# A change to a kernel

A Trainium2 kernel in raw Bass. Each change is traced through the code before it is run; then its result is given, and at the end why.

## The inputs

From the reference program:

~~~python
D_MODEL = 1024
BATCH = 1
SEQ = 1024
DEPTH = 1
DEC_BATCH = 8
DEC_SEQ = 8
PAST_LEN = 256
PAGE_SIZE = 128
ATT_WIDTH = D_MODEL // 2
SSM_WIDTH = D_MODEL - ATT_WIDTH
HEAD_DIM = 64
V_DIM = 2 * HEAD_DIM
N_HEADS = ATT_WIDTH // V_DIM
SSM_GROUP = 16
N_SSM_GROUPS = SSM_WIDTH // SSM_GROUP
SSM_STATE = 64
N_EXPERTS = 16
N_EXPERT_GROUPS = 4
EXPERTS_PER_GROUP = N_EXPERTS // N_EXPERT_GROUPS
TOP_K = 2
D_EXPERT = 512
Q_BLOCK = 128
DN_ALPHA = (2 * DEPTH) ** 0.25
DN_BETA = (8 * DEPTH) ** -0.25
LN_EPS = 1e-5
RMS_EPS = 1e-5
kernel_name = "hymba_s5_diffattn_moe_deepnorm_step"
~~~

The reference program's inputs, by name, type and shape:

~~~text
x_prompt: float32 [1, 1024, 1024]
x_sample: float32 [8, 8, 1024]
cache_k: float32 [1, 20, 128, 4, 128]
cache_v: float32 [1, 20, 128, 4, 128]
state_ssm_re: float32 [1, 8, 32, 64]
state_ssm_im: float32 [1, 8, 32, 64]
page_table: int32 [8, 2]
w_in: float32 [1, 1024, 2048]
w_out: float32 [1, 1024, 1024]
ln1_g: float32 [1, 1024]
ln1_b: float32 [1, 1024]
ln2_g: float32 [1, 1024]
ln2_b: float32 [1, 1024]
lambda_q1: float32 [1, 64]
lambda_k1: float32 [1, 64]
lambda_q2: float32 [1, 64]
lambda_k2: float32 [1, 64]
subln_g: float32 [1, 128]
ssm_lambda_re: float32 [1, 32, 64]
ssm_lambda_im: float32 [1, 32, 64]
ssm_log_dt: float32 [1, 32]
ssm_b_re: float32 [1, 32, 64, 16]
ssm_b_im: float32 [1, 32, 64, 16]
ssm_c_re: float32 [1, 32, 16, 64]
ssm_c_im: float32 [1, 32, 16, 64]
ssm_d: float32 [1, 512]
ssm_w_glu: float32 [1, 512, 512]
ssm_b_glu: float32 [1, 512]
router_w: float32 [1024, 16]
router_bias: float32 [16]
moe_w_gate: float32 [1, 16, 1024, 512]
moe_w_up: float32 [1, 16, 1024, 512]
moe_w_down: float32 [1, 16, 512, 1024]
~~~

## The kernel

This version passes the check below. Parts that the changes do not touch are left out, as marked.

~~~python
from contextlib import ExitStack
import numpy as np
import concourse.bass as bass
from concourse import mybir
F32 = mybir.dt.float32
I32 = mybir.dt.int32
F32R = mybir.dt.float32r
ALU = mybir.AluOpType
ACT = mybir.ActivationFunctionType
AX = mybir.AxisListType
P = 128
D = 1024
KD = D // P
SEQ = 1024
NB_DEC, T_DEC = 8, 8
NS = NB_DEC * T_DEC
N = SEQ + NS
QB = SEQ // P
NBLK = QB + 1
H = 4
# ... lines 21 to 23 left out
NPG = 2
PAST = NPG * PAGE
NPOOL = 20
L = 8
CH = SEQ // L
NC = CH + 1 + NB_DEC
G, GC, ST = 32, 16, 64
PR = G // 2
E, EG = 16, 4
FE = 512
KF = FE // P
NEG = -1.0e30
# ... lines 36 to 38 left out
SLOTB = 128
NSB = (2 * N) // SLOTB + E + 3
USED_PAIRS = (2 * N) // SLOTB // 2
WCOLS = KD * FE * 2 + KF * D
GATE_AT, UP_AT, DOWN_AT = 0, KD * FE, 2 * KD * FE
# ... lines 44 to 47 left out
def rows(b):
    return P if b < QB else NS
# ... lines 50 to 53 left out
    def sem(name):
        taken.append(nc.alloc_semaphore(name))
        return taken[-1]
# ... lines 57 to 59 left out
        self.eng, self.sem, self.n = eng, sem, 0
# ... lines 61 to 65 left out
def attend(nc, io, s):
    steps = [(h, i) for h in range(H) for i in (range(QB) if h % 2 == 0 else range(QB - 1, -1, -1))]
    with ExitStack() as c:
        sb = lambda n, sh, dt=F32: c.enter_context(nc.sbuf_tensor(n, sh, dt))
        sem = semaphores(nc, c)
        biases = sb("bias", [P, H - 1, SEQ])
        bias = [s.bias0] + [biases[:, h, :] for h in range(H - 1)]
# ... lines 73 to 92 left out
        with nc.Block() as block:
# ... lines 94 to 213 left out
            def square(act, n):
# ... lines 215 to 218 left out
                nc.scalar.activation(sq[:, :], s.o[:, i, h * P:(h + 1) * P], ACT.Square,
                                     accum_out=s.ss[:, i, h:h + 1]).then_inc(squared, 1)
            @block.scalar
            def _(act):
                def exps(n):
# ... lines 224 to 227 left out
                    for j in range(2):
                        act.wait_ge(biased, 2 * n + j + 1)
                        nc.scalar.activation(Ex[n % 2][j][:, 0:nk], S[n % 2][j][:, 0:nk], ACT.Exp,
                                             scale=-1.0, bias=nm[:, n, j:j + 1], accum_out=l[:, n, j:j + 1]).then_inc(exped, 1)
# ... lines 232 to 253 left out
def sample(nc, io, s):
    KC = PAST + NS
    STEP = NPG * NS + T_DEC
    with ExitStack() as c:
        sb = lambda n, sh, dt=F32: c.enter_context(nc.sbuf_tensor(n, sh, dt))
        sem = semaphores(nc, c)
# ... lines 260 to 278 left out
        def keys_of(h, b, n):
            at = halves[h % 2][b // 4] + b % 4 * PAST
            return s.raw[:, at:at + n * PAST]
        sq = keys_of(0, 0, 1)[0:NS, 0:P]
        def own_page(k, b, j):
            at = b * (NPG * NS) + j * NS
            return own[k][:, at:at + NS]
        with nc.Block() as block:
# ... lines 287 to 299 left out
            def _(pe):
# ... lines 301 to 324 left out
                def values(h0):
# ... lines 326 to 331 left out
                    for b in range(NB_DEC):
                        for j in range(NPG):
                            done = b == NB_DEC - 1 and j == NPG - 1
# ... lines 335 to 354 left out
            def _(dve):
# ... lines 356 to 363 left out
                def scale(h):
# ... lines 365 to 402 left out
            def _(act):
# ... lines 404 to 409 left out
                def exp(h):
                    act.wait_ge(m["negated"], h + 1)
                    nc.scalar.activation(Ex[h % 2][:, :], Ex[h % 2][:, :], ACT.Exp, bias=st[:, h, 1:2],
                                         accum_out=st[:, h, 2:3]).then_inc(m["exped"], 1)
# ... lines 414 to 421 left out
                for h in range(H):
# ... lines 423 to 425 left out
                    nc.scalar.activation(sq, s.o[0:NS, QB, h * P:(h + 1) * P], ACT.Square,
                                         accum_out=s.ss[0:NS, QB, h:h + 1]).then_inc(m["squared"], 1)
def own_columns(qm, r, h, e, j):
    at = (h * NB_DEC + e) * NS + j * T_DEC
# ... lines 430 to 435 left out
def wide(ap, n):
    return ap.unsqueeze(2).to_broadcast([ap.shape[0], ap.shape[1], n])
def mid(ap, n):
    return ap.unsqueeze(1).to_broadcast([ap.shape[0], n, ap.shape[1]])
# ... lines 440 to 451 left out
def project_scan(nc, io, s):
# ... lines 453 to 476 left out
    with ExitStack() as c:
        sb = lambda n, sh, dt=F32: c.enter_context(nc.sbuf_tensor(n, sh, dt))
        sem = semaphores(nc, c)
# ... lines 480 to 500 left out
        th, kk, rr, ra = (shared[:, 256 + 2 * PR * n:256 + 2 * PR * (n + 1)].rearrange("p (z q) -> p z q", z=2)
# ... lines 502 to 527 left out
        (par_in, e_ready, h_in, us_in, g_sent, out_sent, seq, cseq, dts, angles, exps, absd, sines, zeroed,
         a_ready, b_ready, negated, ca_ready, k_made, k_kept, vt_made, vt_kept, u_made, u_kept, us_made, us_kept, t_made,
         t_kept, v_made, v_kept, hs_ready, y_made, squared, cubed, tanhed, gelued) = (sem("sc_" + n) for n in (
# ... lines 531 to 538 left out
        def load_chunk(eng, n):
            g, k = divmod(n, KD)
            eng.dma_start(raw[:, n % RING, :], wv[:, k, w_at[g]:w_at[g] + W]).then_inc(w_in[n % RING], 16)
        with nc.Block() as block:
            @block.sync
            def _(sp):
                def load_x(b):
# ... lines 546 to 549 left out
                    sp.dma_start(xn[b % 2][0:rows(b), :], src).then_inc(x_in[b % 2], 16)
# ... lines 551 to 642 left out
            def _(pe):
# ... lines 644 to 654 left out
                def tile(i):
# ... lines 656 to 667 left out
                    for k in range(KD):
                        if i == 0 or group_of[i - 1] != g:
                            pe.wait_ge(w_split, KD * g + k + 1)
                        def ops(a, b):
# ... lines 672 to 675 left out
                            at, n, m = spans[kind[2]]
# ... lines 677 to 738 left out
                def outputs(k):
                    pe.wait_ge(hs_ready, k + 1)
                    pe.wait_ge(ca_ready, k + 1)
                    for q in range(QP):
                        for step in range(3):
                            for p in range(2):
# ... lines 745 to 751 left out
                                if q % 2 and step == 2:
                                    last.then_inc(y_made, 1)
# ... lines 754 to 765 left out
            def _(pool):
# ... lines 767 to 772 left out
                def powers_of_c(k):
# ... lines 774 to 785 left out
                    pool.sem_inc(ca_ready, 1)
                def rotations(k):
# ... lines 788 to 805 left out
                    pool.sem_inc(e_ready, 1)
                for k in range(NQ):
# ... lines 808 to 812 left out
                    pool.sem_inc(negated, 1)
# ... lines 814 to 816 left out
                    else:
                        pool.wait_ge(y_made, 4 * k)
# ... lines 819 to 822 left out
            def _(dve):
# ... lines 824 to 848 left out
                def angles_of_a():
# ... lines 850 to 863 left out
                    dve.sem_inc(absd, 1)
                def factors():
# ... lines 866 to 870 left out
                    dve.sem_inc(a_ready, 1)
# ... lines 872 to 893 left out
                def powers_of_b(k, some):
                    q = slice(QP * k, QP * k + QP)
                    bre, bim = quarter_parts(qp[k % 2])[0:2]
                    for b in some:
# ... lines 898 to 905 left out
                        if b == 0:
                            dve.sem_inc(b_ready, 1)
# ... lines 908 to 923 left out
                def states(k):
# ... lines 925 to 946 left out
                    dve.sem_inc(hs_ready, 1)
                def gelu(k):
# ... lines 949 to 951 left out
                    for j in range(4):
                        dve.wait_ge(tanhed, 4 * k + j + 1)
# ... lines 954 to 988 left out
            def _(act):
# ... lines 990 to 1054 left out
                def gelu(k):
                    for j in range(4):
                        act.wait_ge(y_made, 4 * k + j + 1)
                        nc.scalar.activation(ty[:, ycols(j), :], ybank(j), ACT.Square, scale=0.044715 ** 0.5) \
                            .then_inc(squared, 1)
                    for j in range(4):
                        act.wait_ge(cubed, 4 * k + j + 1)
                        nc.scalar.activation(ty[:, ycols(j), :], ty[:, ycols(j), :], ACT.Tanh, scale=0.7978845608028654) \
                            .then_inc(tanhed, 1)
# ... lines 1064 to 1067 left out
                for i in range(len(tiles)):
# ... lines 1069 to 1073 left out
                    if i == 2:
                        act.wait_ge(angles, 1)
                        nc.scalar.activation(mg[:, 0, :], ld[:, :], ACT.Exp).then_inc(exps, 1)
                        nc.scalar.activation(mg[:, 1, :], ld[:, :], ACT.Exp, scale=float(L)).then_inc(exps, 1)
# ... lines 1078 to 1106 left out
def mix(nc, io, s):
# ... lines 1108 to 1110 left out
    with ExitStack() as c:
        sb = lambda n, sh, dt=F32: c.enter_context(nc.sbuf_tensor(n, sh, dt))
        sem = semaphores(nc, c)
# ... lines 1114 to 1119 left out
        gcol = sb("gcol", [P, 1])
# ... lines 1121 to 1149 left out
        with nc.Block() as block:
            @block.sync
            def _(sp):
                sp.dma_start(gcol[:, :], io["subln_g"].rearrange("o v -> v o")).then_inc(g_in, 16)
# ... lines 1154 to 1165 left out
                sp.dma_start(s.count[:, :], io["c_count"]).then_inc(route_in, 16)
                sp.dma_start(lg[:, :], io["ln1_g"].to_broadcast([P, D])).then_inc(l_in, 16)
                sp.dma_start(lb[:, :], io["ln1_b"].to_broadcast([P, D])).then_inc(l_in, 16)
# ... lines 1169 to 1172 left out
                sp.dma_start(s.x1d[N:N + SLOTB, D:ROW], nul[:, 0:E]).then_inc(pad_sent, 16)
                sp.wait_ge(scaled, NBLK)
                sp.dma_start(s.raw[:, slice(*PIECES[0])], expert_weights(io, 0, 0)).then_inc(first_in, 16)
                sp.wait_ge(o_turned, NBLK)
                sp.wait_ge(z_made, len(glu))
                sp.wait_ge(pad_sent, 48)
                sp.dma_start(s.raw[:, slice(*PIECES[1])], expert_weights(io, 0, 1)).then_inc(first_in, 16)
                for b in range(NBLK):
                    r = rows(b)
                    sp.wait_ge(normed, b + 1)
                    for dst in (s.x1d, s.acc):
                        sp.dma_start(dst[b * P:b * P + r, 0:D], rr[b % 2][0:r, :]).then_inc(x_out[b % 2], 16)
                    if b + 2 < NBLK:
# ... lines 1186 to 1188 left out
                        sp.dma_start(xn[b % 2][0:rows(b + 2), :], src).then_inc(x_in[b % 2], 16)
# ... lines 1190 to 1194 left out
            def _(pe):
# ... lines 1196 to 1204 left out
                for i, (k, n) in enumerate(glu):
                    if i >= 4:
                        pe.wait_ge(tanhed, i - 3)
# ... lines 1208 to 1211 left out
                    last.then_inc(z_made, 1)
                    if i < NBLK:
                        turn_o(i)
                pe.wait_ge(tanhed, len(glu))
# ... lines 1216 to 1269 left out
            def _(dve):
# ... lines 1271 to 1279 left out
                def low_a(b, p):
# ... lines 1281 to 1286 left out
                    else:
                        dst, high = (part[:, 3 + p, 0:r].rearrange("p (n t) -> p n t", t=L) for part in (lo, hi))
# ... lines 1289 to 1299 left out
                for i, (k, n) in enumerate(glu):
                    a, m = spans[n]
                    dve.wait_ge(tanhed, i + 1)
# ... lines 1303 to 1306 left out
                    if i < KD:
                        dve.wait_ge(w_high, i + 1)
                        nc.vector.tensor_tensor(wo[1][:, i, :], rr[i % 2][:, :], wo[0][:, i, :].bitcast(F32),
                                                ALU.subtract).then_inc(w_split, 1)
# ... lines 1311 to 1318 left out
                nc.vector.memset(s.lgt[:, QB, :], 0.0).then_inc(lgt_zeroed, 1)
                dve.wait_ge(l_in, 32)
                for b in range(NBLK):
# ... lines 1322 to 1333 left out
                    def root(ap, b=b):
                        dve.sem_inc(var_ready, 1)
# ... lines 1336 to 1342 left out
            def _(act):
                def keep_o(b):
                    r = rows(b)
                    act.wait_ge(o_turned, b + 1)
                    nc.scalar.activation(s.aT[:, :, b * P:b * P + r],
                                         bk[4 + b % 2][:, :].rearrange("p (h t) -> p h t", h=H)[:, :, 0:r],
                                         ACT.Copy, scale=gcol[:, 0:1]).then_inc(o_kept, 1)
# ... lines 1350 to 1365 left out
                for i, (k, n) in enumerate(glu):
                    a, m = spans[n]
                    act.wait_ge(z_made, i + 1)
                    if i >= 2:
                        act.wait_ge(s_made, i - 1)
                    nc.scalar.activation(tg[i % 2][:, 0:m], bk[i % 4][:, 0:m], ACT.Tanh, bias=bh[:, k:k + 1], scale=0.25) \
                        .then_inc(tanhed, 1)
# ... lines 1373 to 1376 left out
                    if i < KD:
                        act.wait_ge(wo_in[i % 2], 16 * (i // 2 + 1))
                        nc.scalar.activation(wo[0][:, i, :], rr[i % 2][:, :], ACT.Copy).then_inc(w_high, 1)
# ... lines 1380 to 1387 left out
                def keep_logits(b):
# ... lines 1389 to 1392 left out
                    func, scale = (ACT.Copy, 1.0) if b < QB - 1 else (ACT.Tanh, 0.5)
                    nc.scalar.activation(s.lgt[0:r, b, :], bk[6 + b % 2][0:r, 0:E], func, scale=scale).then_inc(l_kept, 1)
                for b in range(NBLK):
# ... lines 1396 to 1401 left out
                    if b == QB:
                        act.wait_ge(l_kept, QB - 1)
# ... lines 1404 to 1421 left out
def route(nc, io, s):
    with ExitStack() as c:
        sb = lambda n, sh, dt=F32: c.enter_context(nc.sbuf_tensor(n, sh, dt))
        sem = semaphores(nc, c)
        rb, before, tok, count = s.rb, s.before, s.tok, s.count
# ... lines 1427 to 1438 left out
        top, over, half = (sb("r_" + n, [1, 1]) for n in "top over half".split())
# ... lines 1440 to 1454 left out
        with nc.Block() as block:
            @block.sync
            def _(sp):
                sp.wait_ge(gates_ready, 1)
                rows_of = s.x1d[0:SEQ, D:ROW].rearrange("(b p) e -> p b e", p=P)
                sp.dma_start(rows_of, gate[:, 0:QB, :]).then_inc(gates_sent, 16)
                sp.dma_start(s.x1d[SEQ:N, D:ROW], gate[0:NS, QB, :]).then_inc(gates_sent, 16)
                sp.wait_ge(gates_sent, 32)
            @block.scalar
            def _(act):
                for i in range(2):
                    for n in range(4):
                        at = quarter(i, n)
# ... lines 1468 to 1470 left out
                act.dma_start(s.raw[:, slice(*PIECES[2])], expert_weights(io, e, 2)).then_inc(s.down_in, 16)
            @block.gpsimd
            def _(pool):
# ... lines 1474 to 1476 left out
                for j in range(2):
                    nc.gpsimd.indirect_dma_start(s.xg[j][:, :], None, s.x1d,
                                                 bass.IndirectOffsetOnAxis(ap=s.held[:, j:j + 1], axis=0)) \
                        .then_inc(s.gathered[j], 16)
# ... lines 1481 to 1500 left out
            def _(dve):
# ... lines 1502 to 1532 left out
                dve.sem_inc(m_ready, 1)
# ... lines 1534 to 1540 left out
                tt(A(gate), A(gate), wide(ws[:, :], E), ALU.mult).then_inc(gates_ready, 1)
# ... lines 1542 to 1563 left out
                tt(A(holds), A(hot), wide(tok[:, :], WIDE), ALU.mult).then_inc(holds_ready, 1)
                for some in parts:
                    tt(same[:, some, :], mid(count[:, :], some.stop - some.start), wide(flat(place)[:, some], P),
                       ALU.is_equal).then_inc(same_ready, 1)
                dve.wait_ge(placed, 1)
                ch(ts(padded[:, :], held[:, 0:NSB + 1], 0.0, pad_row[:, 0:1], ALU.is_equal, ALU.mult))
                stt(s.held[:, 0:NSB + 1], held[:, 0:NSB + 1], -1.0, padded[:, :], ALU.add, ALU.add).then_inc(held_ready, 1)
                ch(ts(ne[:, :], nb[0:1, :], 0.0, None, ALU.is_gt))
                ts(far[:, :], ne[:, :], -FAR, FAR, ALU.mult, ALU.add)
                nc.vector.tensor_reduce(top[:, :], ne[:, :], AX.X, ALU.add)
                ch(nc.vector.tensor_tensor_scan(w0[:, :], ones[0:1, 0:E], ne[:, :], 0.0, ALU.mult, ALU.add))
                tt(far[:, :], far[:, :], end[0:1, :], ALU.add)
                ch(ts(w0[:, :], w0[:, :], ne[:, 0:1], None, ALU.subtract))
                tt(A(past), wide(count[0:1, 0:NSB + 1], E), mid(far[:, :], NSB + 1), ALU.is_ge)
                ch(tt(among[:, :, :], wide(count[0:1, 0:E], E), mid(w0[:, :], E), ALU.is_gt))
                nc.vector.tensor_reduce(eb[:, :], A(past), AX.X, ALU.add)
                ts(over[:, :], top[:, :], 1.0, None, ALU.add)
                ch(nc.vector.tensor_reduce(es[:, :], among[:, :, :], AX.X, ALU.add))
                ch(ts(eb[:, :], eb[:, :], 1.0, top[:, :], ALU.add, ALU.min))
                ts(s.order[:, :], es[:, :], E - 1.0, None, ALU.min).then_inc(ordered, 1)
                nc.vector.tensor_copy(s.wtab[:, 1, :], eb[:, :])
                ts(s.wtab[:, 0, :], eb[:, :], 1.0, ne[:, 0:1], ALU.add, ALU.subtract)
                nc.vector.memset(new[:, 0:1], 1.0)
                ts(early_on[:, :], eb[:, :], top[:, :], None, ALU.is_lt)
                ts(half[:, :], end[0:1, E - 1:E], 0.5, -0.25, ALU.mult, ALU.add)
                ch(tt(new[:, 1:], eb[:, 1:], eb[:, 0:NSB], ALU.subtract))
                nc.vector.tensor_copy(s.wtab[:, 2, :], new[:, :])
                ts(es[:, :], count[0:1, 0:E], ne[:, 0:1], over[:, 0:1], ALU.add, ALU.min)
                tt(s.wtab[:, 3, :], new[:, :], early_on[:, :], ALU.mult)
                ch(ts(half[:, :], half[:, :], MAGIC, None, ALU.add))
                ts(s.split_by[:, :], es[:, :], 4.0, None, ALU.mult)
                ch(ts(half[:, :], half[:, :], MAGIC, None, ALU.subtract))
                ch(ts(s.more_pairs[:, 0:1], half[:, :], 1.0, None, ALU.subtract))
TOGETHER = ((0,), (1,), (2, 3), (4, 5), (6, 7, 8))
ACT_STATS = (2, 3, 4, 5, 6, 7)
def expert_weights(io, e, i):
    v = io[("moe_w_gate", "moe_w_up", "moe_w_down")[i]][0].rearrange("e (p k) f -> e p (k f)", p=P)
    return v[bass.ds(e, 1), :, :].rearrange("o p n -> p (o n)")
def experts(nc, io, s):
    with ExitStack() as c:
        sb = lambda n, sh, dt=F32: c.enter_context(nc.sbuf_tensor(n, sh, dt))
        sem = semaphores(nc, c)
        whi, wlo = s.whi, sb("wlo", [P, WCOLS], F32R)
        idxc, xg, gathered = s.idxc, s.xg, s.gathered
        xs = [[sb(f"exs{j}{i}", [P, D], F32R) if i + j else s.x_hi for i in range(2)] for j in range(2)]
        hs = [[sb(f"ehs{j}{i}", [P, FE], F32R) for i in range(2)] for j in range(2)]
        yb = [sb(f"eyb{j}", [P, D]) for j in range(2)]
        th = [sb(f"eth{j}", [P, FE]) for j in range(2)]
        hh = [sb(f"ehh{j}", [P, FE]) for j in range(2)]
        idxs, gcol = sb("idxs", [P, 1], I32), sb("egate", [P, 1])
# ... lines 1614 to 1623 stand in the diff
         y_made, y_kept) = (sem("ex_" + n) for n in "idx_kept x_split g_made gu_made tanhed halfway "
                            "act_done h_turned h_kept h_split y_made y_kept".split())
        hi_made = [sem(f"ex_hi{i}") for i in range(3)]
        lo_made = [sem(f"ex_lo{i}") for i in range(3)]
        w_in = [sem(f"ex_w{i}") for i in range(2)] + [s.down_in]
        again = sem("ex_again")
        z = [s.raw[:, b * D:(b + 1) * D] for b in range(NBLK)]
        cst, mv = sb("cst", [P, 2, 6]), sb("cmv", [P, NBLK, 5])
        warm = sb("warm", [P, 1])
        mean, var, rstd, part = (mv[:, :, k] for k in range(4))
# ... lines 1634 to 1640 stand in the diff
                block(2 * bb + 1, 1, bb + 2)
                block(2 * bb + 2, 0, bb + 2)
# ... lines 1643 to 1650 stand in the diff
        def entry(eng, row, b, lo, hi):
            return eng.value_load(s.wtab[0:1, row, bass.ds(b, 1)], min_val=lo, max_val=hi)
        with nc.Block() as block:
            @block.sync
            def _(sp):
                for i in range(2):
                    sp.sem_inc(w_in[i], 16)
                sp.dma_start(s.lg2[:, :], io["ln2_g"].to_broadcast([P, D])).then_inc(l_in, 16)
                sp.dma_start(s.lb2[:, :], io["ln2_b"].to_broadcast([P, D])).then_inc(l_in, 16)
                with sp.Fori(1, E) as r:
                    e = sp.value_load(s.order[0:1, bass.ds(r, 1)], min_val=0, max_val=E - 1)
                    free = sp.value_load(s.split_by[0:1, bass.ds(r, 1)], min_val=4, max_val=4 * E + 4)
                    for i in range(2):
                        sp.wait_ge(w_in[i], 16 * r)
                        sp.wait_ge(lo_made[i], free)
                        sp.dma_start(s.raw[:, slice(*PIECES[i])], expert_weights(io, e, i)).then_inc(w_in[i], 16)
# ... lines 1667 to 1675 stand in the diff
                    r = rows(b)
                    sp.wait_ge(biased, b + 1)
                    dst = io["y_prompt"][0, b * P:(b + 1) * P, :] if b < QB else io["y_sample"].rearrange("b t d -> (b t) d")
                    sp.dma_start(dst, z[b][0:r, :]).then_inc(o_out, 16)
                sp.wait_ge(o_out, 16 * NBLK)
            @block.gpsimd
            def _(pool):
                def gather(b, j):
                    nc.gpsimd.tensor_copy(idxc[j][:, :], s.held[:, bass.ds(b, 1)]).then_inc(idx_kept, 1)
                    pool.wait_ge(idx_kept, b + 1)
                    pool.sem_inc(gather_next, 1)
                    pool.wait_ge(idx_kept, 1)
# ... lines 1688 to 1700 stand in the diff
                    nc.gpsimd.indirect_dma_start(s.acc, bass.IndirectOffsetOnAxis(ap=idxs[:, 0:1], axis=0),
                                                 yb[j][:, :], None, compute_op=ALU.add).then_inc(added, 16)
                pool.sem_inc(idx_kept, 2)
                def block_(b, j, loads):
                    r = entry(pool, 1, b, 1, E)
                    e = pool.value_load(s.order[0:1, bass.ds(r - 1, 1)], min_val=0, max_val=E - 1)
                    pool.wait_ge(x_turned, b + 1)
                    nc.gpsimd.tensor_copy(s.slot_gate[:, bass.ds(b, 1)], xg[j][:, bass.ds(D + e, 1)]).then_inc(gate_kept, 1)
                    pool.wait_ge(gate_kept, b + 1)
# ... lines 1710 to 1721 stand in the diff
                    pe.wait_ge(gathered[j], 16 * loads)
                    xv = xg[j][:, 0:D].rearrange("t (p k) -> t k p", k=KD)
                    for k in range(KD):
                        last = pe.transpose(psX[:, k * P:(k + 1) * P], xv[:, k, :], s.ident[:, :])
                    last.then_inc(x_turned, 1)
                def product(out, x, steps, at, wait_for=None):
                    for k in range(steps):
                        if wait_for is not None and k % (steps // 4) == 0:
                            wait_for(k // (steps // 4))
                        hi, lo = (part[:, k * P:(k + 1) * P] for part in x)
                        w_hi, w_lo = (part[:, at(k):at(k) + 512] for part in (whi, wlo))
                        pe.matmul(out, hi, w_hi, start=(k == 0), stop=False)
                        pe.matmul(out, hi, w_lo, start=False, stop=False)
                        last = pe.matmul(out, lo, w_hi, start=False, stop=(k == steps - 1))
                    return last
                def gate_up(b, j):
                    done = 4 * entry(pe, 1, b, 1, E) + 1
                    pe.wait_ge(x_split, b + 1)
                    if from_block(b, 1):
                        pe.wait_ge(act_done, b)
                    product(psG[:, :], xs[j], KD, lambda k: GATE_AT + k * FE,
                            lambda c: pe.wait_ge(lo_made[0], done + c)).then_inc(g_made, 1)
                    product(psU[:, :], xs[j], KD, lambda k: UP_AT + k * FE,
                            lambda c: pe.wait_ge(lo_made[1], done + c)).then_inc(gu_made, 1)
                def turn_h(b, j):
                    pe.wait_ge(act_done, b + 1)
                    if from_block(b, 1):
                        pe.wait_ge(h_split, b)
                    hv = hh[j][:, :].rearrange("t (p k) -> t k p", k=KF)
                    for k in range(KF):
                        last = pe.transpose(psH[:, k * P:(k + 1) * P], hv[:, k, :], s.ident[:, :])
                    last.then_inc(h_turned, 1)
                def down(b, j):
                    done = 4 * entry(pe, 1, b, 1, E) + 1
                    pe.wait_ge(h_split, b + 1)
                    if from_block(b, 1):
                        pe.wait_ge(y_kept, b)
                    for half in range(2):
                        last = product(psY[:, half * 512:half * 512 + 512], hs[j], KF,
                                       lambda k: DOWN_AT + k * D + half * 512,
                                       (lambda c: pe.wait_ge(lo_made[2], done + c)) if half == 0 else None)
                    last.then_inc(y_made, 1)
                def block_(b, j, loads):
                    gate_up(b, j)
                    pe.wait_ge(x_split, b + 1)
                    turn_x(b + 1, 1 - j, loads)
                    if from_block(b, 1):
                        down(b - 1, 1 - j)
                    turn_h(b, j)
# ... lines 1771 to 1778 stand in the diff
                    act.wait_ge(w_in[i], 16 * entry(act, 0, b, 1, E))
                    if after is not None:
                        act.wait_ge(*after)
                    for c in range(4):
                        at = quarter(i, c)
                        nc.scalar.activation(whi[:, at], s.raw[:, at], ACT.Copy).then_inc(hi_made[i], 1)
                def keep_x(b, j):
                    act.wait_ge(x_turned, b + 1)
                    if from_block(b, 2):
                        act.wait_ge(gu_made, b - 1)
                    nc.scalar.activation(xs[j][0][:, :], psX[:, :], ACT.Copy).then_inc(x_kept, 1)
                def keep_h(b, j):
                    act.wait_ge(h_turned, b + 1)
                    if from_block(b, 2):
                        act.wait_ge(y_made, b - 1)
                    nc.scalar.activation(hs[j][0][:, :], psH[:, :], ACT.Copy).then_inc(h_kept, 1)
                def keep_y(b, j):
                    act.wait_ge(y_made, b + 1)
                    act.wait_ge(slots_kept, 2 * b + 2)
                    nc.scalar.activation(yb[j][:, :], psY[:, :], ACT.Copy, scale=gcol[:, 0:1]).then_inc(y_kept, 1)
                def load_down(r):
                    e = act.value_load(s.order[0:1, bass.ds(r, 1)], min_val=0, max_val=E - 1)
                    act.dma_start(s.raw[:, slice(*PIECES[2])], expert_weights(io, e, 2)).then_inc(w_in[2], 16)
                for i in range(3):
                    act.sem_inc(hi_made[i], 4)
                with act.If(entry(act, 0, 0, 1, E) > 1):
                    for i in range(2):
                        act.wait_ge(w_in[i], 32)
                        for c in range(4):
                            at = quarter(i, c)
                            nc.scalar.activation(whi[:, at], s.raw[:, at], ACT.Copy).then_inc(again, 1)
                    act.wait_ge(again, 8)
                    act.wait_ge(w_in[2], 16)
                    load_down(1)
                for i in range(2):
                    act.sem_inc(hi_made[i], 4)
                keep_x(0, 0)
                def block_(b, j, loads):
                    new = entry(act, 2, b + 1, 0, 1)
                    with act.If(new > 0):
                        high(b + 1, 0, (g_made, b + 1))
                    act.wait_ge(g_made, b + 1)
                    if from_block(b, 2):
                        act.wait_ge(act_done, b - 1)
                    nc.scalar.activation(th[j][:, :], psG[:, :], ACT.Tanh, scale=0.5).then_inc(tanhed, 1)
                    if from_block(b, 1):
                        with act.If(entry(act, 3, b - 1, 0, 1) > 0):
                            r, count = entry(act, 0, b - 1, 1, E - 1), entry(act, 1, b - 1, 1, E)
                            act.wait_ge(lo_made[2], 4 * count + 4)
                            load_down(r)
                    keep_x(b + 1, 1 - j)
                    with act.If(new > 0):
                        high(b + 1, 1, (gu_made, b + 1))
                    if from_block(b, 1):
                        keep_y(b - 1, 1 - j)
                    keep_h(b, j)
                    if from_block(b, 1):
                        new = entry(act, 2, b, 0, 1)
                        with act.If(new > 0):
# ... lines 1838 to 1859 stand in the diff
                        if b in ACT_STATS:
                            act_stats(b)
                    at = slice(some[0], some[-1] + 1)
                    act.wait_ge(var_ready, g + 1)
                    nc.scalar.activation(var[:, at], var[:, at], ACT.Sqrt).then_inc(rooted, 1)
            @block.vector
            def _(dve):
                def low(b, i, chunks=range(4)):
                    before = 4 * entry(dve, 1, b, 1, E)
                    for c in chunks:
                        at = quarter(i, c)
                        dve.wait_ge(hi_made[i], before + c + 1)
                        nc.vector.tensor_tensor(wlo[:, at], s.raw[:, at], whi[:, at].bitcast(F32), ALU.subtract) \
                            .then_inc(lo_made[i], 1)
                def low_x(b, j):
                    dve.wait_ge(x_kept, b + 1)
                    nc.vector.tensor_tensor(xs[j][1][:, :], psX[:, :], xs[j][0][:, :].bitcast(F32), ALU.subtract) \
                        .then_inc(x_split, 1)
                for i in range(3):
                    dve.sem_inc(lo_made[i], 4)
                low(0, 0, (0, 1))
                low_x(0, 0)
                low(0, 0, (2, 3))
                low(0, 1)
                def block_(b, j, loads):
                    new = entry(dve, 2, b + 1, 0, 1)
                    with dve.If(new > 0):
                        low(b + 1, 0)
                    dve.wait_ge(tanhed, b + 1)
                    nc.vector.scalar_tensor_tensor(th[j][:, :], th[j][:, :], 1.0, psG[:, :], ALU.add, ALU.mult) \
                        .then_inc(halfway, 1)
                    dve.wait_ge(halfway, b + 1)
                    dve.wait_ge(gu_made, b + 1)
                    if from_block(b, 2):
                        dve.wait_ge(h_turned, b - 1)
                    nc.vector.scalar_tensor_tensor(hh[j][:, :], th[j][:, :], 0.5, psU[:, :], ALU.mult, ALU.mult) \
                        .then_inc(act_done, 1)
                    low_x(b + 1, 1 - j)
                    with dve.If(new > 0):
                        low(b + 1, 1)
                    dve.wait_ge(h_kept, b + 1)
                    nc.vector.tensor_tensor(hs[j][1][:, :], psH[:, :], hs[j][0][:, :].bitcast(F32), ALU.subtract) \
                        .then_inc(h_split, 1)
                    if from_block(b, 1):
                        new = entry(dve, 2, b, 0, 1)
                        with dve.If(new > 0):
# ... lines 1906 to 1919 stand in the diff
                    at = slice(some[0], some[-1] + 1)
                    mine = [b for b in some if b in ACT_STATS]
                    if mine:
                        dve.wait_ge(act_var, ACT_STATS.index(mine[-1]) + 1)
                    nc.vector.tensor_scalar(var[:, at], var[:, at], EPS / ALPHA ** 2, None, ALU.add).then_inc(var_ready, 1)
                    if mine:
                        of = slice(mine[0], mine[-1] + 1)
                        ch(nc.vector.tensor_scalar(mean[:, of], part[:, of], -32.0, None, ALU.mult))
                def turn_root(g):
                    some = TOGETHER[g]
                    at = slice(some[0], some[-1] + 1)
                    dve.wait_ge(rooted, g + 1)
                    ch(nc.vector.reciprocal(rstd[:, at], var[:, at]))
# ... lines 1933 to 1939 stand in the diff
                guard(0)
                stats(1)
                turn_root(0)
                guard(1)
                normalise(0)
                turn_root(1)
                normalise(1)
                for g in range(2, len(TOGETHER)):
                    if g == len(TOGETHER) - 1:
                        stats(QB)
                    guard(g)
                    turn_root(g)
                    for b in TOGETHER[g]:
                        normalise(b)
def constants():
    ident = np.eye(P, dtype=np.float32)
    slope = 2.0 ** (-8.0 * np.arange(1, H + 1, dtype=np.float32) / H)
    dist = np.arange(P)[:, None] - (np.arange(SEQ)[None, :] - (SEQ - P))
    bias = np.where(dist[:, None, :] >= 0, -slope[None, :, None] * dist[:, None, :], NEG)
    r = np.arange(P)
    first, t = r % (2 * T_DEC) < T_DEC, r % T_DEC
    seq = 2 * (r % NS // (2 * T_DEC)) + r // NS
    past = PAST + t[:, None] - np.arange(PAST)[None, :]
    new = t[:, None] - (np.arange(NS) % T_DEC)[None, :]
# ... lines 1964 to 1969 left out
    before = -1.0 * (r[:, None] >= r[None, :])
    tok = np.arange(NBLK)[None, :] * P + r[:, None] + 1
    tok = np.tile(np.where(tok <= N, tok, 0), (1, 2))
    return {"c_before": f(before), "c_tok": f(tok), "c_count": f(np.tile(r, (P, 1))),
            "c_ident": ident, "c_bias": f(bias),
# ... lines 1975 to 1996 left out
    for ch in range(GC):
# ... lines 1998 to 2002 left out
def program(nc, io):
    s = Stage()
    with ExitStack() as c:
        sb = lambda n, sh, dt=F32: c.enter_context(nc.sbuf_tensor(n, sh, dt))
        s.identz = sb("identz", [P, 2 * P])
        s.ident = s.identz[:, 0:P]
        s.lgt = sb("lgt", [P, NBLK, E])
        s.slot_gate = sb("slot_gate", [P, NSB + 1])
        s.wtab = sb("wtab", [1, 4, NSB + 1], I32)
        s.order = sb("order", [1, E], I32)
        s.split_by = sb("split_by", [1, E], I32)
        s.held = sb("held", [P, NSB + 2], I32)
        s.more_pairs = sb("more_pairs", [1, 1], I32)
# ... lines 2016 to 2021 left out
        with ExitStack() as w:
            with ExitStack() as m:
# ... lines 2024 to 2044 left out
                s.gathered = [gather_sem(f"gathered{j}") for j in range(2)]
# ... lines 2046 to 2048 left out
                s.psX = w.enter_context(nc.psum_tensor("psX", [P, D], F32))
                s.spare = w.enter_context(nc.psum_tensor("spare", [P, 2 * P], F32))
                s.down_in = gather_sem("down_in")
                s.x_turned, s.x_kept = gather_sem("x_turned"), gather_sem("x_kept")
                route(nc, io, s)
            s.lg2, s.lb2 = sb("lg2", [P, D]), sb("lb2", [P, D])
# ... lines 2055 to 2057 left out
        sb = lambda n, sh, dt=F32: c.enter_context(nc.sbuf_tensor(n, sh, dt))
# ... lines 2059 to 2073 left out
def kernel(**inputs):
# ... lines 2075 to 2088 left out
    hs = out["h_sample"].reshape(2, ST, 2, PR, NB_DEC).transpose(2, 4, 3, 0, 1).reshape(2, 1, NB_DEC, G, ST)
    return (out["y_prompt"], out["y_sample"], out["new_k_prompt"], out["new_v_prompt"], hp[0], hp[1],
            out["new_k_sample"], out["new_v_sample"], hs[0], hs[1])
~~~

## The check

Each version is built for the chip and then run in the instruction-level simulator with its race detector on. The run must end, and the outputs must be finite and agree with the reference within bounds. A version can fail by a data race, a semaphore race, a deadlock, NaN or inf, wrong values, a read of memory that it has not written, or a refusal by the build. The simulator fills memory that was never written with NaN and refuses most reads of bytes that still belong to an earlier tile.

## Change 1, to the kernel above

~~~diff
--- before.py
+++ after.py
@@ -1614,10 +1614,13 @@
         all_sent, gather_next, l_in = sem("ex_all_sent"), sem("ex_gather_next"), sem("ex_l_in")
         slots_kept, added, add_next = sem("ex_slots_kept"), sem("ex_added"), sem("ex_add_next")
         gate_kept, gate_next = sem("ex_gate_kept"), sem("ex_gate_next")
-        psG = c.enter_context(nc.psum_tensor("psG", [P, FE], F32))
-        psU = c.enter_context(nc.psum_tensor("psU", [P, FE], F32))
+        psGU = c.enter_context(nc.psum_tensor("psGU", [P, 2 * FE], F32))
+        psG, psU = psGU[:, 0:FE], psGU[:, FE:2 * FE]
         psY = c.enter_context(nc.psum_tensor("psY", [P, D], F32))
         psX = s.psX
+        yh, yl = xs[1]
+        whose = wlo[:, 0:NBLK * P]
+        slot_of, slots_at = sb("slot_of", [P, 1]), sb("slots_at", [P, NBLK])
         psH = c.enter_context(nc.psum_tensor("psH", [P, FE], F32))
         x_turned, x_kept = s.x_turned, s.x_kept
         (idx_kept, x_split, g_made, gu_made, tanhed, halfway, act_done, h_turned, h_kept, h_split,
@@ -1634,7 +1637,10 @@
         all_added, loads_in, cseq, mean_made, act_var, var_ready, rooted, weighted, biased, o_out = (
             sem("co_" + n) for n in "all_added loads_in seq mean act_var var rooted weighted biased o_out".split())
         z_in = [sem(f"co_z{b}") for b in range(NBLK)]
-        def over_blocks(eng, block):
+        y_high, y_split, z_made = sem("co_y_high"), sem("co_y_split"), sem("co_z_made")
+        whole = [psX[:, :], psGU[:, :], psY[:, :]]
+        joined = [[whole[b % 3][:, h * 512:(h + 1) * 512] for h in range(2)] for b in range(NBLK)]
+        def over_blocks(eng, block, last):
             more = eng.value_load(s.more_pairs[0:1, 0:1], min_val=USED_PAIRS - 1, max_val=NSB // 2 - 3)
             block(0, 0, 1)
             def pair(bb):
@@ -1643,8 +1649,10 @@
             pair(0)
             pair(1)
             with eng.Fori(2, NSB // 2 - 2) as bb:
-                with eng.If(bb <= more):
+                with eng.If(bb < more):
                     pair(bb)
+            block(2 * more + 1, 1, more + 2)
+            last(2 * more + 2)
             return more
         def from_block(b, n):
             return type(b) is not int or b >= n
@@ -1667,9 +1675,16 @@
                 sp.wait_ge(l_in, 32)
                 for i in range(2):
                     sp.wait_ge(w_in[i], 16 * E)
-                sp.wait_ge(loads_in, 1)
+                top = entry(sp, 1, NSB, 1, E)
+                more = sp.value_load(s.more_pairs[0:1, 0:1], min_val=USED_PAIRS - 1, max_val=NSB // 2 - 3)
+                for i in range(2):
+                    sp.wait_ge(lo_made[i], 4 * top + 4)
                 sp.wait_ge(all_added, 1)
+                sp.wait_ge(added, 32 * more + 32)
                 for b in range(NBLK):
+                    if b == QB:
+                        sp.wait_ge(lo_made[2], 4 * top + 4)
+                        sp.wait_ge(loads_in, 1)
                     r = rows(b)
                     sp.dma_start(z[b][0:r, :], s.acc[b * P:b * P + r, :]).then_inc(z_in[b], 16)
                 for b in range(NBLK):
@@ -1688,13 +1703,15 @@
                     nc.gpsimd.indirect_dma_start(xg[j][:, :], None, s.x1d,
                                                  bass.IndirectOffsetOnAxis(ap=idxc[j][:, 0:1], axis=0)) \
                         .then_inc(gathered[j], 16)
-                def add_rows(b, j):
+                def slots(b):
                     if from_block(b, 1):
                         pool.wait_ge(added, 16 * b)
                         pool.sem_inc(gate_next, 1)
                     nc.gpsimd.tensor_copy(gcol[:, :], s.slot_gate[:, bass.ds(b, 1)]).then_inc(slots_kept, 1)
                     nc.gpsimd.tensor_copy(idxs[:, :], s.held[:, bass.ds(b, 1)]).then_inc(slots_kept, 1)
                     pool.wait_ge(slots_kept, 2 * b + 2)
+                def add_rows(b, j):
+                    slots(b)
                     pool.wait_ge(y_kept, b + 1)
                     pool.sem_inc(add_next, 1)
                     pool.wait_ge(slots_kept, 2)
@@ -1710,12 +1727,19 @@
                     gather(b + 2, j)
                     if from_block(b, 1):
                         add_rows(b - 1, 1 - j)
-                more = over_blocks(pool, block_)
-                add_rows(2 * more + 2, 0)
-                pool.wait_ge(added, 32 * more + 48)
-                pool.wait_ge(gathered[0], 16 * more + 48)
+                def last(b):
+                    r = entry(pool, 1, b, 1, E)
+                    e = pool.value_load(s.order[0:1, bass.ds(r - 1, 1)], min_val=0, max_val=E - 1)
+                    pool.wait_ge(x_turned, b + 1)
+                    nc.gpsimd.tensor_copy(s.slot_gate[:, bass.ds(b, 1)], xg[0][:, bass.ds(D + e, 1)]).then_inc(gate_kept, 1)
+                    pool.wait_ge(gate_kept, b + 1)
+                    pool.sem_inc(gate_next, 1)
+                    add_rows(b - 1, 1)
+                    slots(b)
+                more = over_blocks(pool, block_, last)
+                pool.sem_inc(all_added, 1)
+                pool.wait_ge(gathered[0], 16 * more + 32)
                 pool.wait_ge(gathered[1], 16 * more + 32)
-                pool.sem_inc(all_added, 1)
             @block.tensor
             def _(pe):
                 def turn_x(b, j, loads):
@@ -1771,8 +1795,38 @@
                 keep_busy(pe, s, 3)
                 turn_x(0, 0, 1)
                 keep_busy(pe, s, 3)
-                more = over_blocks(pe, block_)
-                down(2 * more + 2, 0)
+                def last(b):
+                    done = 4 * entry(pe, 1, b, 1, E) + 1
+                    pe.wait_ge(x_split, b + 1)
+                    pe.wait_ge(act_done, b)
+                    product(psG[:, :], xs[0], KD, lambda k: GATE_AT + k * FE,
+                            lambda c: pe.wait_ge(lo_made[0], done + c)).then_inc(g_made, 1)
+                    down(b - 1, 1)
+                    product(psU[:, :], xs[0], KD, lambda k: UP_AT + k * FE,
+                            lambda c: pe.wait_ge(lo_made[1], done + c)).then_inc(gu_made, 1)
+                    turn_h(b, 0)
+                    down(b, 0)
+                over_blocks(pe, block_, last)
+                def carry(b):
+                    pe.wait_ge(z_in[b], 16)
+                    if b >= 3:
+                        pe.wait_ge(weighted, b - 2)
+                    for h in range(2):
+                        pe.matmul(joined[b][h], s.ident[0:rows(b), :], z[b][0:rows(b), h * 512:(h + 1) * 512],
+                                  start=True, stop=False)
+                def join(b):
+                    for h in range(2):
+                        at = slice(h * 512, (h + 1) * 512)
+                        pe.matmul(joined[b][h], whose[:, b * P:(b + 1) * P], yh[:, at], start=False, stop=False)
+                        last = pe.matmul(joined[b][h], whose[:, b * P:(b + 1) * P], yl[:, at], start=False, stop=True)
+                    last.then_inc(z_made, 1)
+                carry(0)
+                carry(1)
+                pe.wait_ge(y_split, 1)
+                for b in range(NBLK):
+                    join(b)
+                    if b + 2 < NBLK:
+                        carry(b + 2)
             @block.scalar
             def _(act):
                 def high(b, i, after=None):
@@ -1838,22 +1892,37 @@
                             high(b, 2, (y_made, b))
                     else:
                         high(0, 2)
-                more = over_blocks(act, block_)
-                keep_y(2 * more + 2, 0)
+                def last(b):
+                    act.wait_ge(g_made, b + 1)
+                    act.wait_ge(act_done, b - 1)
+                    nc.scalar.activation(th[0][:, :], psG[:, :], ACT.Tanh, scale=0.5).then_inc(tanhed, 1)
+                    with act.If(entry(act, 3, b - 1, 0, 1) > 0):
+                        r, count = entry(act, 0, b - 1, 1, E - 1), entry(act, 1, b - 1, 1, E)
+                        act.wait_ge(lo_made[2], 4 * count + 4)
+                        load_down(r)
+                    keep_y(b - 1, 1)
+                    keep_h(b, 0)
+                    with act.If(entry(act, 2, b, 0, 1) > 0):
+                        high(b, 2, (y_made, b))
+                more = over_blocks(act, block_, last)
+                act.wait_ge(y_made, 2 * more + 3)
+                act.wait_ge(slots_kept, 4 * more + 6)
+                nc.scalar.activation(yh[:, :], psY[:, :], ACT.Copy, scale=gcol[:, 0:1]).then_inc(y_high, 1)
                 loads = entry(act, 0, NSB, 1, E)
                 act.wait_ge(w_in[2], 16 * loads)
                 act.sem_inc(loads_in, 1)
                 nc.scalar.activation(warm[:, :], gcol[:, :], ACT.Sqrt)
                 def act_stats(b):
-                    act.wait_ge(z_in[b], 16)
-                    junk = yb[1][:, :]
+                    act.wait_ge(z_made, b + 1)
+                    junk = yb[0][:, :]
                     n = ACT_STATS.index(b) + 1
                     if n > 1:
                         act.wait_ge(act_var, n - 1)
-                    nc.scalar.activation(junk, z[b][:, :], ACT.Copy, scale=-1.0 / (32 * D), accum_out=part[:, b:b + 1]) \
+                    tile = whole[b % 3]
+                    nc.scalar.activation(junk, tile, ACT.Copy, scale=-1.0 / (32 * D), accum_out=part[:, b:b + 1]) \
                         .then_inc(mean_made, 1)
                     act.wait_ge(mean_made, n)
-                    nc.scalar.activation(junk, z[b][:, :], ACT.Square, scale=1.0 / 32, bias=part[:, b:b + 1],
+                    nc.scalar.activation(junk, tile, ACT.Square, scale=1.0 / 32, bias=part[:, b:b + 1],
                                          accum_out=var[:, b:b + 1]).then_inc(act_var, 1)
                 for g, some in enumerate(TOGETHER):
                     for b in some:
@@ -1906,14 +1975,36 @@
                             low(b, 2)
                     else:
                         low(0, 2)
-                over_blocks(dve, block_)
+                def last(b):
+                    dve.wait_ge(tanhed, b + 1)
+                    nc.vector.scalar_tensor_tensor(th[0][:, :], th[0][:, :], 1.0, psG[:, :], ALU.add, ALU.mult) \
+                        .then_inc(halfway, 1)
+                    dve.wait_ge(halfway, b + 1)
+                    dve.wait_ge(gu_made, b + 1)
+                    dve.wait_ge(h_turned, b - 1)
+                    nc.vector.scalar_tensor_tensor(hh[0][:, :], th[0][:, :], 0.5, psU[:, :], ALU.mult, ALU.mult) \
+                        .then_inc(act_done, 1)
+                    dve.wait_ge(h_kept, b + 1)
+                    nc.vector.tensor_tensor(hs[0][1][:, :], psH[:, :], hs[0][0][:, :].bitcast(F32), ALU.subtract) \
+                        .then_inc(h_split, 1)
+                    with dve.If(entry(dve, 2, b, 0, 1) > 0):
+                        low(b, 2)
+                more = over_blocks(dve, block_, last)
                 ch = Chain(dve, cseq)
+                dve.wait_ge(slots_kept, 4 * more + 6)
+                ch(nc.vector.tensor_copy(slot_of[:, :], idxs[:, :]))
+                ch(nc.vector.tensor_scalar(slots_at[:, :], s.count[:, 0:NBLK], -float(P), slot_of[:, 0:1], ALU.mult, ALU.add))
+                ch(nc.vector.tensor_tensor(whose.rearrange("p (b n) -> p b n", b=NBLK), mid(s.count[:, :], NBLK),
+                                           wide(slots_at[:, :], P), ALU.is_equal))
+                dve.wait_ge(y_high, 1)
+                nc.vector.scalar_tensor_tensor(yl[:, :], psY[:, :], gcol[:, 0:1], yh[:, :].bitcast(F32),
+                                               ALU.mult, ALU.subtract).then_inc(y_split, 1)
                 ch(nc.vector.memset(mv[:, QB, :], 1.0))
                 def stats(b):
                     r = rows(b)
-                    dve.wait_ge(z_in[b], 16)
-                    nc.vector.bn_stats(cst[0:r, 0, :], z[b][0:r, 0:512])
-                    ch(nc.vector.bn_stats(cst[0:r, 1, :], z[b][0:r, 512:D]))
+                    dve.wait_ge(z_made, b + 1)
+                    nc.vector.bn_stats(cst[0:r, 0, :], joined[b][0][0:r, :])
+                    ch(nc.vector.bn_stats(cst[0:r, 1, :], joined[b][1][0:r, :]))
                     ch(nc.vector.bn_aggr(mv[0:r, b, 0:2], cst[0:r, :, :].rearrange("p a b -> p (a b)")))
                 def guard(g):
                     some = TOGETHER[g]
@@ -1933,7 +2024,8 @@
                 def normalise(b):
                     r = rows(b)
                     zb = z[b][0:r, :]
-                    nc.vector.scalar_tensor_tensor(zb, zb, mean[0:r, b:b + 1], s.lg2[0:r, :], ALU.subtract, ALU.mult)                         .then_inc(weighted, 1)
+                    dve.wait_ge(z_made, b + 1)
+                    nc.vector.scalar_tensor_tensor(zb, whole[b % 3][0:r, :], mean[0:r, b:b + 1], s.lg2[0:r, :], ALU.subtract, ALU.mult)                         .then_inc(weighted, 1)
                     dve.wait_ge(weighted, b + 1)
                     nc.vector.scalar_tensor_tensor(zb, zb, rstd[0:r, b:b + 1], s.lb2[0:r, :], ALU.mult, ALU.add)                         .then_inc(biased, 1)
                 stats(0)
~~~

### Trace

**Step 1, inventory of the diff.**
- PSUM: `psG` and `psU` become halves of `psGU` [128,1024]. `yh, yl = xs[1]`, `whose = wlo[:, 0:1152]`; new small tiles `slot_of`, `slots_at`.
- Three new semaphores; `whole` and `joined` name psX, psGU and psY as three rotating accumulators.
- `over_blocks`: `bb < more`, then block `2*more+1`, then `last(2*more+2)`.
- SP: new waits ahead of the z loads.
- Pool: `slots` split from `add_rows`; `last`; changed gather counts.
- PE: `last`, `carry`, `join`. ACT: `last`, `yh`, statistics from PSUM, `junk` now `yb[0]`. DVE: `last`, `whose`, `yl`, statistics and normalise from PSUM.

**Step 2, PSUM.** psX takes two banks, spare one, psGU two, psY two, psH one: eight. Each `joined` half is 512 fp32, exactly one bank, so its `start=True` clears only its own bank. The Trainium skill's PSUM page says the clear covers the whole 2 KiB bank, and no second group is open in the same bank.

**Step 3, loop count.** Formerly pairs 0..more gave blocks to 2·more+2. Now pairs 0..more-1 reach 2·more, then 2·more+1, then the last. USED_PAIRS-1 is 7, so static pairs 0 and 1 always run legitimately; with more=15 the last block is 32, inside 37 columns. `more_pairs` rounds end/2-0.25 and subtracts 1: end=20 gives 9 and blocks 0..20; end=21 gives the same. No used block is lost.

**Step 4, can `last` deadlock?** Take b=16 (more=7). PE waits x_split 17, from `low_x(b + 1, 1 - j)` in block 15 with xs[0]; act_done 16 also comes from block 15. `down(15, 1)` waits h_split 16, y_kept 15 and lo_made[2], all produced during block 15. U then needs lo_made[1], likewise from block 15. ACT's tanh needs only g_made 17; `keep_y(15)` needs y_made 16 and slots_kept 32, which Pool gives in `add_rows(15)` before its y_kept wait. DVE then has tanhed and gu_made, gives act_done 17, PE turns h, ACT keeps it after h_turned 17. `high(b,2,(y_made,b))` waits y_made 16, already reached. h_split 17 and lo_made[2] release `down(16, 0)`. Everything advances.

**Step 5, Pool counts.** Gathers on j=0 are the first one plus even blocks 0..2·more: more+2, hence `16 * more + 32`. Odd blocks 1..2·more+1 give the same. `last` copies xg[0] after x_turned b+1, whose PE transpose waited for the gather. `slots(16)` waits added 256, all adds through block 15, before overwriting gcol and idxs. Its two copies bring slots_kept to 34 = 4·7+6, as awaited.

**Step 6, is z loaded too early?** z[0..7] are raw columns 0..8191 by `GATE_AT, UP_AT, DOWN_AT`; z[8] starts the down part. SP waits all w_in loads, then lo_made[0] and [1] at 4·top+4: starting at 4, expert 1 makes 8, expert top makes 4·top+4. `wtab` row 1 at NSB equals top. The DVE subtraction follows ACT's copy, so both readers of raw are finished. For z[8] lo_made[2] and loads_in protect the down part. `added >= 32*more+32` means blocks 0..2·more+1 have landed in acc; the last block is deliberately joined on PE instead. The `PIECES` line is left out; the printed offsets are used.

**Step 7, selector.** `c_count` repeats 0..127 on every partition. slots_at[p,b] = idx[p]-128b, and whose[p,128b+n] is 1 where n equals that. As stationary operand this gives out[n] += y[p], the scatter required. Pad indices from N=1088 fall in rows 64 and up of tile 8, which are not sent. A NaN pad row would spread through 0·NaN; the gate columns are zeroed by the printed pad DMA, and `pad_sent, 48` counts three such sends, two of them not printed.

Does `s.count` still live in this stage? It is loaded in `mix` and read in `route`. Its allocation is left out, so no failure can be claimed, but a residual risk stays.

**Step 8, overwritten buffers.** DVE writes `whose` over gate wlo after its gu_made 17 wait; matmuls complete in order, so G has read it. The remaining `down` uses columns from 8192. `yh` overwrites xs[1][0], last read by block 15's products; ACT waits y_made 17, later on PE. `yl` reads psY after y_high, so the two readers of those banks are ordered. `yl` follows the chained `whose`, and y_split releases PE. One input of the `scalar_tensor_tensor` is PSUM, the other SBUF: legal. Both join operands are F32R, both carry operands F32; for tile 8 both have 64 partitions.

`junk = yb[0]`: the add of block 14 read it, finished before slots_kept 34, which ACT waited on.

**Step 9, rotating tiles.** carry(0) writes psX: x_split 17 was waited on, and keep_x preceded it. carry(1) writes psGU: turn_h waited act_done 17, after ACT's tanh and both DVE reads. carry(2) writes psY only after y_split. Then carry(3) waits weighted 1, carry(4) weighted 2, carry(5) weighted 3, carry(8) weighted 6.

Progress: stats(1) needs z_made 2, available without any weighted. normalise(0) and (1) free carries 3 and 4, so join(3) gives z_made 4 and act_stats(2), (3) run. Their normalises give weighted 4, freeing carries 5 and 6, and joins 4 and 5. Group (4,5) gives weighted 6, freeing carries 7 and 8; joins 6 to 8 follow, and stats(8) needs z_made 9 only then. No cycle.

**Step 10, are readers ordered?** ACT reads tile b for statistics; DVE reads it in normalise only after rooted, which follows those statistics. The next carry waits for weighted, later than both. In the final group DVE stats(8) uses psY while ACT uses psX and psGU: different banks. normalise writes `zb` after z_made, hence after carry read z. lg2 is covered through SP's l_in wait, z_in, carry and z_made.

**Step 11, weighing.** No printed line gives a race, hang or wrong index. The riskiest new access is the reuse of psX, psGU and psY, closed by `pe.wait_ge(weighted, b - 2)` and y_split. The lifetime of `s.count` is the remaining doubt. The forecast is a pass.

Verdict before the run: it passes the check (chance of passing: 73 in 100).

### Result

The version passed the check. It also gave the right result on a Trainium2 chip.

## Why change 1 passed

A near version read memory that it had not written, or went out of bounds:

~~~text
RuntimeError: Attempt to read data for sbuf tensor slot_gate (id: 8) accessed memory that's uninitialized
~~~

From that version to this one:

~~~diff
--- before.py
+++ after.py
@@ -1729,4 +1729,10 @@
                         add_rows(b - 1, 1 - j)
                 def last(b):
+                    r = entry(pool, 1, b, 1, E)
+                    e = pool.value_load(s.order[0:1, bass.ds(r - 1, 1)], min_val=0, max_val=E - 1)
+                    pool.wait_ge(x_turned, b + 1)
+                    nc.gpsimd.tensor_copy(s.slot_gate[:, bass.ds(b, 1)], xg[0][:, bass.ds(D + e, 1)]).then_inc(gate_kept, 1)
+                    pool.wait_ge(gate_kept, b + 1)
+                    pool.sem_inc(gate_next, 1)
                     add_rows(b - 1, 1)
                     slots(b)
~~~

The easiest place to break was the last block's gate column. In `block_`, each block fills only its own column, with `nc.gpsimd.tensor_copy(s.slot_gate[:, bass.ds(b, 1)], xg[j][:, bass.ds(D + e, 1)])`. The change stops `over_blocks` at block `2 * more + 1` and hands block `2 * more + 2` to `last`, so no `block_` call writes that column any more. `slots(b)` inside `last` then copies that column into `gcol`, which scales `yh` and `yl`.

The version holds because `last` repeats the copy, after `pool.wait_ge(x_turned, b + 1)`, and waits `gate_kept` at `b + 1` before it calls `slots(b)`. With more = 7, column 16 is written there and read by `slots(16)`, after `add_rows(15, 1)`.

The near version differs only by these six lines, and its run stopped on uninitialized `slot_gate`. The message names the tensor but not the instruction; the reader is likely the `gcol` copy in `slots(b)`.

The deciding rule, that a read of unwritten bytes is refused, comes from the check and the message; who writes the column comes from the code. What a chip would do with the near version was not run.

The trace in hindsight. The forecast was right. Step 5 came nearest: it placed the `xg[0]` copy after `x_turned`, but never asked who else writes that `slot_gate` column; no other line does.

Step 4 is false in "ACT's tanh needs only g_made 17": it also waits act_done 15, which block 14 supplies, so progress stands. Step 6 is false in "SP waits all w_in loads": SP waits w_in[0] and w_in[1]; w_in[2] is waited on ACT, which then raises loads_in.

The recounted sums hold: slots_kept 34, added 256, gathers 16·more+32, carry waits weighted 1 to 6.

The pass settles for this run the doubts on `s.count` and the pad rows. Steps 6 and 7 rested partly on left-out lines. Step 7's "rows 64 and up of tile 8" covers only pad indices up to 1151: the printed pad DMA fills rows 1088 to 1215 of `x1d`, and an index from 1152 up would match no column of `whose`, which is equally harmless.

To carry over. When the last trip of a loop is peeled into its own function, list every buffer column the loop body wrote for that trip, and check that the peeled code writes it before its first read.
